# Moving four modulation pieces from the norm stage into the output-projection stage: ring order, PE fillers and ScalarE row copies

A Trainium2 kernel in raw Bass, reviewed for correctness before it was run.

## The reference

~~~python
import math
import jax, jax.numpy as jnp
from jax import lax
import numpy as np
D_MODEL = 1024
BATCH = 1
SEQ = 256
DEPTH = 2
GRID_W = 64
CTX_LEN = 256
Q_BLOCK = 128
EPS = 1e-6
ROPE_BASE = 10000.0
N_MOD = 6
SC_WIDTH = D_MODEL // 2
SC_IN = 3 * SC_WIDTH
SC_KERNEL = 3
MLA_V = 128
MLA_NOPE = 128
MLA_ROPE = 64
MLA_HEADS = (D_MODEL - SC_WIDTH) // MLA_V
MLA_Q_RANK = 3 * D_MODEL // 8
MLA_KV_RANK = D_MODEL // 4
EVEN_IN = SC_IN + MLA_Q_RANK + MLA_KV_RANK + MLA_ROPE
MLA_SCALE = (MLA_NOPE + MLA_ROPE) ** -0.5
DIFF_WIDTH = 3 * D_MODEL // 4
DIFF_HEAD = 64
DIFF_HEADS = DIFF_WIDTH // (2 * DIFF_HEAD)
DIFF_SCALE = DIFF_HEAD ** -0.5
FNET_WIDTH = D_MODEL - DIFF_WIDTH
FNET_GROUPS = 4
FNET_GROUP_DIM = FNET_WIDTH // FNET_GROUPS
ODD_IN = 3 * DIFF_WIDTH + FNET_WIDTH
D_FF = ((8 * D_MODEL // 3 + 127) // 128) * 128
N_EXPERTS = 8
TOP_K = 2
kernel_name = 'hybrid_diffusion_conv_mla_diffattn_fnet_moe'
def _rms_norm(x, g):
    xf = x.astype(jnp.float32)
    y = xf * lax.rsqrt(jnp.mean(xf * xf, axis=-1, keepdims=True) + EPS)
    return (y * g.astype(jnp.float32)).astype(x.dtype)
def _ada(cond, w, b):
    m = (jax.nn.silu(cond) @ w + b)[:, None, :]
    return jnp.split(m, N_MOD, axis=-1)
def _modulate(h, shift, scale):
    return h * (1 + scale) + shift
def _axial_rope(rows, rot_dim):
    row = jnp.repeat(jnp.arange(rows, dtype=jnp.float32), GRID_W)
    col = jnp.tile(jnp.arange(GRID_W, dtype=jnp.float32), rows)
    n_freq = rot_dim // 4
    inv = ROPE_BASE ** (-jnp.arange(n_freq, dtype=jnp.float32) / n_freq)
    ang = jnp.concatenate([row[:, None] * inv, col[:, None] * inv], axis=-1)
    return jnp.cos(ang), jnp.sin(ang)
def _apply_rope(x, rope):
    cos, sin = rope
    shape = (1, x.shape[1]) + (1,) * (x.ndim - 3) + (cos.shape[-1],)
    cos, sin = cos.reshape(shape), sin.reshape(shape)
    x1, x2 = jnp.split(x.astype(jnp.float32), 2, axis=-1)
    return jnp.concatenate([x1 * cos - x2 * sin, x1 * sin + x2 * cos], axis=-1).astype(x.dtype)
def _map_query_blocks(fn, q):
    B, T = q.shape[:2]
    nb = T // Q_BLOCK
    qb = jnp.moveaxis(q.reshape((B, nb, Q_BLOCK) + q.shape[2:]), 1, 0)
    out = lax.map(fn, qb)
    return jnp.moveaxis(out, 0, 1).reshape((B, T) + out.shape[3:])
def _swiglu(h, wg, wu, wd):
    return (jax.nn.silu(h @ wg) * (h @ wu)) @ wd
def _moe(h, router_w, w_gate, w_up, w_down):
    logits = (h @ router_w).astype(jnp.float32)
    top_v, top_i = lax.top_k(logits, TOP_K)
    top_w = jax.nn.softmax(top_v, axis=-1)
    gates = jnp.einsum('btk,btke->bte', top_w, jax.nn.one_hot(top_i, N_EXPERTS, dtype=jnp.float32)).astype(h.dtype)
    out = jnp.zeros_like(h)
    for e in range(N_EXPERTS):
        out = out + gates[..., e:e + 1] * _swiglu(h, w_gate[e], w_up[e], w_down[e])
    return out
def _short_conv(z, conv_w):
    b_gate, c_gate, u = jnp.split(z, 3, axis=-1)
    u = c_gate * u
    conv = lax.conv_general_dilated(u, conv_w[:, None, :], window_strides=(1,), padding=((SC_KERNEL // 2, SC_KERNEL // 2),),
                                    dimension_numbers=('NWC', 'WIO', 'NWC'), feature_group_count=SC_WIDTH)
    return b_gate * conv
def _mla_q(zq, q_norm_g, w_uq, rope):
    B, T = zq.shape[:2]
    q = (_rms_norm(zq, q_norm_g) @ w_uq).reshape(B, T, MLA_HEADS, MLA_NOPE + MLA_ROPE)
    q_nope, q_pe = q[..., :MLA_NOPE], q[..., MLA_NOPE:]
    if rope is not None:
        q_pe = _apply_rope(q_pe, rope)
    return jnp.concatenate([q_nope, q_pe], axis=-1)
def _mla_kv(zkv, kv_norm_g, w_ukv, rope):
    B, T = zkv.shape[:2]
    kv = (_rms_norm(zkv[..., :MLA_KV_RANK], kv_norm_g) @ w_ukv).reshape(B, T, MLA_HEADS, MLA_NOPE + MLA_V)
    k_nope, v = kv[..., :MLA_NOPE], kv[..., MLA_NOPE:]
    k_pe = zkv[..., MLA_KV_RANK:][:, :, None, :]
    if rope is not None:
        k_pe = _apply_rope(k_pe, rope)
    k = jnp.concatenate([k_nope, jnp.broadcast_to(k_pe, (B, T, MLA_HEADS, MLA_ROPE))], axis=-1)
    return k, v
def _mla_block(qb, k, v):
    s = jnp.einsum('bqhd,bkhd->bhqk', qb, k).astype(jnp.float32) * MLA_SCALE
    p = jax.nn.softmax(s, axis=-1).astype(v.dtype)
    return jnp.einsum('bhqk,bkhd->bqhd', p, v)
def _even_mixer(h, hc, rope, w_in, conv_w, q_norm_g, w_uq, kv_norm_g, w_ukv, w_out, need_ctx):
    B, T, _ = h.shape
    z = h @ w_in
    a_lat = _short_conv(z[..., :SC_IN], conv_w)
    q_lat = _mla_q(z[..., SC_IN:SC_IN + MLA_Q_RANK], q_norm_g, w_uq, rope)
    k_lat, v_lat = _mla_kv(z[..., SC_IN + MLA_Q_RANK:], kv_norm_g, w_ukv, rope)
    if need_ctx:
        zc = hc @ w_in
        k_ctx, v_ctx = _mla_kv(zc[..., SC_IN + MLA_Q_RANK:], kv_norm_g, w_ukv, None)
    else:
        k_ctx, v_ctx = _mla_kv(hc @ w_in[:, SC_IN + MLA_Q_RANK:], kv_norm_g, w_ukv, None)
    k_all = jnp.concatenate([k_ctx, k_lat], axis=1)
    v_all = jnp.concatenate([v_ctx, v_lat], axis=1)
    b_lat = _map_query_blocks(lambda qb: _mla_block(qb, k_all, v_all), q_lat)
    y = jnp.concatenate([a_lat, b_lat.reshape(B, T, -1)], axis=-1) @ w_out
    yc = None
    if need_ctx:
        L = hc.shape[1]
        a_ctx = _short_conv(zc[..., :SC_IN], conv_w)
        q_ctx = _mla_q(zc[..., SC_IN:SC_IN + MLA_Q_RANK], q_norm_g, w_uq, None)
        b_ctx = _map_query_blocks(lambda qb: _mla_block(qb, k_ctx, v_ctx), q_ctx)
        yc = jnp.concatenate([a_ctx, b_ctx.reshape(hc.shape[0], L, -1)], axis=-1) @ w_out
    return y, yc
def _diff_q(zq, rope):
    B, T = zq.shape[:2]
    q = zq.reshape(B, T, DIFF_HEADS, 2, DIFF_HEAD)
    return q if rope is None else _apply_rope(q, rope)
def _diff_kv(zkv, rope):
    B, T = zkv.shape[:2]
    k = zkv[..., :DIFF_WIDTH].reshape(B, T, DIFF_HEADS, 2, DIFF_HEAD)
    if rope is not None:
        k = _apply_rope(k, rope)
    v = zkv[..., DIFF_WIDTH:].reshape(B, T, DIFF_HEADS, 2 * DIFF_HEAD)
    return k, v
def _diff_block(qb, k, v, lam, subln_g, lam_init):
    s = jnp.einsum('bqhmd,bkhmd->bhmqk', qb, k).astype(jnp.float32) * DIFF_SCALE
    p = jax.nn.softmax(s, axis=-1)
    a = (p[:, :, 0] - lam * p[:, :, 1]).astype(v.dtype)
    o = jnp.einsum('bhqk,bkhe->bqhe', a, v)
    return _rms_norm(o, subln_g) * (1.0 - lam_init)
def _fourier(f):
    B, T, _ = f.shape
    g = f.reshape(B, T, FNET_GROUPS, FNET_GROUP_DIM).astype(jnp.float32)
    y = jnp.fft.fftn(g, axes=(1, 3), norm='ortho').real
    return y.reshape(B, T, FNET_WIDTH).astype(f.dtype)
def _odd_mixer(h, hc, rope, w_in, lam_p, subln_g, w_out, lam_init, need_ctx):
    B, T, _ = h.shape
    lp = lam_p.astype(jnp.float32)
    lam = jnp.exp(jnp.sum(lp[0] * lp[1])) - jnp.exp(jnp.sum(lp[2] * lp[3])) + lam_init
    z = h @ w_in
    q_lat = _diff_q(z[..., :DIFF_WIDTH], rope)
    k_lat, v_lat = _diff_kv(z[..., DIFF_WIDTH:3 * DIFF_WIDTH], rope)
    if need_ctx:
        zc = hc @ w_in
        k_ctx, v_ctx = _diff_kv(zc[..., DIFF_WIDTH:3 * DIFF_WIDTH], None)
    else:
        k_ctx, v_ctx = _diff_kv(hc @ w_in[:, DIFF_WIDTH:3 * DIFF_WIDTH], None)
    k_all = jnp.concatenate([k_ctx, k_lat], axis=1)
    v_all = jnp.concatenate([v_ctx, v_lat], axis=1)
    c_lat = _map_query_blocks(lambda qb: _diff_block(qb, k_all, v_all, lam, subln_g, lam_init), q_lat)
    d_lat = _fourier(z[..., 3 * DIFF_WIDTH:])
    y = jnp.concatenate([c_lat.reshape(B, T, DIFF_WIDTH), d_lat], axis=-1) @ w_out
    yc = None
    if need_ctx:
        L = hc.shape[1]
        q_ctx = _diff_q(zc[..., :DIFF_WIDTH], None)
        c_ctx_out = _map_query_blocks(lambda qb: _diff_block(qb, k_ctx, v_ctx, lam, subln_g, lam_init), q_ctx)
        d_ctx = _fourier(zc[..., 3 * DIFF_WIDTH:])
        yc = jnp.concatenate([c_ctx_out.reshape(hc.shape[0], L, DIFF_WIDTH), d_ctx], axis=-1) @ w_out
    return y, yc
def setup_inputs(seed: int = 0) -> dict:
    key = jax.random.key(seed)
    ks = iter(list(jax.random.split(key, 32)))
    ne, no = (DEPTH + 1) // 2, DEPTH // 2
    D, F, E = D_MODEL, D_FF, N_EXPERTS
    def nrm(shape, std):
        return std * jax.random.normal(next(ks), shape, jnp.float32)
    def gain(shape):
        return 1.0 + nrm(shape, 0.02)
    return {
        'x': nrm((BATCH, SEQ, D), 1.0),
        'c': nrm((BATCH, D), 1.0),
        'ctx': nrm((BATCH, CTX_LEN, D), 1.0),
        'c_ctx': nrm((D,), 1.0),
        'ev_mod_w': nrm((ne, D, N_MOD * D), 0.5 * D ** -0.5),
        'ev_mod_b': nrm((ne, N_MOD * D), 0.02),
        'ev_norm_g': gain((ne, 4, D)),
        'ev_w_in': nrm((ne, D, EVEN_IN), D ** -0.5),
        'ev_conv_w': nrm((ne, SC_KERNEL, SC_WIDTH), SC_KERNEL ** -0.5),
        'ev_q_norm_g': gain((ne, MLA_Q_RANK)),
        'ev_w_uq': nrm((ne, MLA_Q_RANK, MLA_HEADS * (MLA_NOPE + MLA_ROPE)), MLA_Q_RANK ** -0.5),
        'ev_kv_norm_g': gain((ne, MLA_KV_RANK)),
        'ev_w_ukv': nrm((ne, MLA_KV_RANK, MLA_HEADS * (MLA_NOPE + MLA_V)), MLA_KV_RANK ** -0.5),
        'ev_w_out': nrm((ne, D, D), D ** -0.5),
        'ev_ffn_gate': nrm((ne, D, F), D ** -0.5),
        'ev_ffn_up': nrm((ne, D, F), D ** -0.5),
        'ev_ffn_down': nrm((ne, F, D), F ** -0.5),
        'od_mod_w': nrm((no, D, N_MOD * D), 0.5 * D ** -0.5),
        'od_mod_b': nrm((no, N_MOD * D), 0.02),
        'od_norm_g': gain((no, 4, D)),
        'od_w_in': nrm((no, D, ODD_IN), D ** -0.5),
        'od_lambda': nrm((no, 4, DIFF_HEAD), 0.1),
        'od_subln_g': gain((no, 2 * DIFF_HEAD)),
        'od_w_out': nrm((no, D, D), D ** -0.5),
        'od_router': nrm((no, D, E), D ** -0.5),
        'od_exp_gate': nrm((no, E, D, F), D ** -0.5),
        'od_exp_up': nrm((no, E, D, F), D ** -0.5),
        'od_exp_down': nrm((no, E, F, D), F ** -0.5),
    }
def reference(x, c, ctx, c_ctx, ev_mod_w, ev_mod_b, ev_norm_g, ev_w_in, ev_conv_w, ev_q_norm_g, ev_w_uq,
              ev_kv_norm_g, ev_w_ukv, ev_w_out, ev_ffn_gate, ev_ffn_up, ev_ffn_down, od_mod_w, od_mod_b,
              od_norm_g, od_w_in, od_lambda, od_subln_g, od_w_out, od_router, od_exp_gate, od_exp_up, od_exp_down):
    rows = x.shape[1] // GRID_W
    rope_mla = _axial_rope(rows, MLA_ROPE)
    rope_diff = _axial_rope(rows, DIFF_HEAD)
    c_ctx_row = c_ctx[None, :]
    for i in range(DEPTH):
        j = i // 2
        even = i % 2 == 0
        need_ctx = i < DEPTH - 1
        if even:
            mod_w, mod_b, norm_g = ev_mod_w[j], ev_mod_b[j], ev_norm_g[j]
            ffn = lambda t: _swiglu(t, ev_ffn_gate[j], ev_ffn_up[j], ev_ffn_down[j])
        else:
            mod_w, mod_b, norm_g = od_mod_w[j], od_mod_b[j], od_norm_g[j]
            ffn = lambda t: _moe(t, od_router[j], od_exp_gate[j], od_exp_up[j], od_exp_down[j])
        sh1, sc1, g1, sh2, sc2, g2 = _ada(c, mod_w, mod_b)
        csh1, csc1, cg1, csh2, csc2, cg2 = _ada(c_ctx_row, mod_w, mod_b)
        h = _modulate(_rms_norm(x, norm_g[0]), sh1, sc1)
        hc = _modulate(_rms_norm(ctx, norm_g[0]), csh1, csc1)
        if even:
            y, yc = _even_mixer(h, hc, rope_mla, ev_w_in[j], ev_conv_w[j], ev_q_norm_g[j], ev_w_uq[j],
                                ev_kv_norm_g[j], ev_w_ukv[j], ev_w_out[j], need_ctx)
        else:
            lam_init = 0.8 - 0.6 * math.exp(-0.3 * i)
            y, yc = _odd_mixer(h, hc, rope_diff, od_w_in[j], od_lambda[j], od_subln_g[j], od_w_out[j],
                               lam_init, need_ctx)
        x = x + g1 * _rms_norm(y, norm_g[1])
        h2 = _modulate(_rms_norm(x, norm_g[2]), sh2, sc2)
        x = x + g2 * _rms_norm(ffn(h2), norm_g[3])
        if need_ctx:
            ctx = ctx + cg1 * _rms_norm(yc, norm_g[1])
            hc2 = _modulate(_rms_norm(ctx, norm_g[2]), csh2, csc2)
            ctx = ctx + cg2 * _rms_norm(ffn(hc2), norm_g[3])
    return x
_drawn_inputs = setup_inputs
def setup_inputs(seed=0):
    import zlib
    import numpy as np
    out = dict(_drawn_inputs(seed))
    spreads = {}
    factors = {'ev_q_norm_g': 4.879, 'ev_kv_norm_g': 7.227, 'od_subln_g': 4.159}
    for name, (base, spread) in spreads.items():
        noise = np.random.default_rng([zlib.crc32(name.encode()), seed]).standard_normal(out[name].shape)
        drawn = base * np.exp(spread * noise) if base else spread * noise
        out[name] = __import__('jax').numpy.asarray(drawn.astype(out[name].dtype))
    for name, factor in factors.items():
        out[name] = (out[name] * factor).astype(out[name].dtype)
    return out
~~~

## The kernel before

This version passed the check below.

Parts that the change does not touch are left out, as marked.

~~~python
import math
from contextlib import ExitStack
import concourse.bass as bass
import numpy as np
from concourse import mybir
ALU = mybir.AluOpType
ACT = mybir.ActivationFunctionType
AX = mybir.AxisListType
F32 = mybir.dt.float32
F32R = mybir.dt.float32r
I32 = mybir.dt.int32
P = 128
D = 1024
KD = D // P
TL = 256
T = 512
FF = 2816
NF = FF // P
NE = 8
EPS = 1e-6
HEADS = 4
QR, KVR = 3, 2
MLA_SCALE = (128 + 64) ** -0.5
DH = 6
DIFF_SCALE = 64 ** -0.5
LAM_INIT = 0.8 - 0.6 * math.exp(-0.3)
LN_EXP = "natural_log_exp_and_others"
PIECE = 2048
N_MOD = 48
MOD_FIRST, MOD_WIN = 8, 18
WIN = 9
S_WOUT, S_GU, S_DOWN, S_OIN, S_OOUT, S_MOE = 57, 61, 83, 94, 104, 108
PER_EXPERT = 33
AHEAD = 3
MOD_LAYER0 = 24
M_WOUT, M_GU, M_DOWN, M_OIN, M_OOUT, MAIN = 9, 13, 35, 46, 56, 60
MOE_STREAM = 2 + NE * PER_EXPERT + AHEAD
EARLY_SLOTS = 3
OIN_COLUMNS = (0, 1, 2, 9, 3, 4, 5, 6, 7, 8)
SLOTS = 11
SPLITS = 3
def s_win(p):
    return MOD_FIRST + 3 * p
def s_mod(n):
    if n < MOD_FIRST:
        return n
    m = n - MOD_FIRST
    return MOD_FIRST + 3 * (m // 2) + 1 + m % 2 if m < MOD_WIN else MOD_FIRST + WIN + MOD_WIN + m - MOD_WIN
def s_main(i):
    if M_OIN <= i < M_OOUT:
        i = M_OIN + OIN_COLUMNS[i - M_OIN]
    return s_win(i) if i < WIN else S_WOUT + i - WIN
NORM_MODS, ATT_MODS, GAP_MODS = 16, 35, 40
def ring_order():
    mods = lambda a, b: [("mod", n) for n in range(a, b)]
    main = lambda a, b: [("main", i) for i in range(a, b)]
    return (mods(0, MOD_FIRST - 2) + main(0, 1) + mods(MOD_FIRST - 2, MOD_FIRST) + main(1, WIN) + mods(MOD_FIRST, NORM_MODS) + main(M_WOUT, M_WOUT + 3)
            + mods(NORM_MODS, ATT_MODS) + main(M_WOUT + 3, M_GU + 2) + mods(ATT_MODS, GAP_MODS) + main(M_GU + 2, M_OIN + 2)
            + mods(GAP_MODS, GAP_MODS + 5) + main(M_OIN + 2, M_OIN + 3) + mods(GAP_MODS + 5, GAP_MODS + 6) + main(M_OIN + 3, M_OIN + 4)
            + mods(GAP_MODS + 6, N_MOD) + main(M_OIN + 4, MAIN))
OIN_F, OIN_K, OIN_V, OIN = 3, 4, 7, 10
RING = ring_order()
RING_AT = {e: p for p, e in enumerate(RING)}
VEC = {}
_at = 0
for _n, _w in (("cond", 16), ("mod_b0", 96), ("mod_b1", 96), ("norm0", 64), ("norm1", 64), ("conv", 12),
               ("qn", QR), ("kvn", KVR), ("subln", 1), ("lam", 4), ("router", 64)):
    VEC[_n] = (_at, _w)
    _at += _w
NVEC = _at
N_E1, N_Q, N_KV, N_EYL, N_EYC, N_E2L, N_E2C, N_EFL, N_EFC, N_O1L, N_O1C, N_OY, N_O2 = range(13)
LATENT, CONTEXT, ALL = (0, TL), (TL, T), (0, T)
NORM_DIM = {N_Q: QR * P, N_KV: KVR * P}
NORM_COLS = {N_EYL: LATENT, N_E2L: LATENT, N_EYC: CONTEXT, N_E2C: CONTEXT, N_EFL: LATENT, N_EFC: CONTEXT, N_O1L: LATENT,
             N_O1C: CONTEXT, N_OY: LATENT, N_O2: LATENT}
NORM_BANK = {N_EYC: 5, N_E2C: 5, N_EFC: 5, N_O1C: 5}
def each(n, count=KD):
    return [(n, k) for k in range(count)]
OUT_UNITS = [(0, 0), (0, 1), (1, 0), (2, 0), (3, 0), (1, 1), (2, 1), (3, 1)]
GU_UNITS = [(m, h) for h in range(2) for m in range(3)]
EY = (N_EYL, N_EYC)
SQ_ORDER = (each(N_E1) + each(N_Q, QR) + each(N_KV, KVR) + [(EY[h], p) for p, h in OUT_UNITS[:6]] + each(N_E2L)[:6]
            + [(N_EYC, 2)] + each(N_E2L)[6:] + [(N_EYC, 3)] + each(N_E2C) + each(N_EFL) + each(N_EFC)
            + each(N_O1L) + each(N_O1C) + each(N_OY) + each(N_O2))
T_ORDER = (each(N_E1) + each(N_Q, QR) + each(N_KV, KVR) + each(N_EYL)
           + [e for k in range(KD) for e in ((N_E2L, k), (N_EYC, k))] + each(N_E2C)
           + each(N_EFL) + each(N_EFC)[:2] + each(N_O1L) + each(N_EFC)[2:] + each(N_O1C) + each(N_OY))
ROOTS = [N_E1, N_Q, N_KV, N_EYL, N_E2L, N_EYC, N_E2C, N_EFL, N_EFC, N_O1L, N_O1C, N_OY, N_O2]
SQ_AT, T_AT, ROOT_AT = ({e: i for i, e in enumerate(order)} for order in (SQ_ORDER, T_ORDER, ROOTS))
RES_BEFORE = {N_E1: 0, N_EYL: 0, N_EYC: KD, N_E2L: KD, N_E2C: 2 * KD, N_EFL: 2 * KD, N_EFC: 3 * KD,
              N_O1L: 3 * KD, N_O1C: 4 * KD, N_OY: 4 * KD, N_O2: 5 * KD}
MOD_BEFORE = {N_E1: 0, N_E2L: KD, N_E2C: 2 * KD, N_O1L: 3 * KD, N_O1C: 4 * KD}
MOD_H_BEFORE = {N_E1: 0, N_E2L: 2 * KD, N_E2C: 3 * KD, N_O1L: 4 * KD, N_O1C: 5 * KD}
def cols_of(n):
    return slice(*NORM_COLS.get(n, ALL))
def halves_of(n):
    lo, hi = NORM_COLS.get(n, ALL)
    return range(lo // TL, hi // TL)
def bank_of(n):
    return NORM_BANK.get(n, 4)
def last_sq(n):
    return 1 + max(i for e, i in SQ_AT.items() if e[0] == n)
def rinv_free(n):
    lo, hi = NORM_COLS.get(n, ALL)
    older = [p for p in ROOTS[:ROOT_AT[n]] if NORM_COLS.get(p, ALL)[0] < hi and lo < NORM_COLS.get(p, ALL)[1]]
    return max([0] + [i + 1 for e, i in T_AT.items() if e[0] in older])
def sums_free(n):
    older = [ROOT_AT[p] + 1 for p in ROOTS[:ROOT_AT[n]] if bank_of(p) == bank_of(n)]
    return max([0] + older)
EVACS = ([("w", p) for p in range(WIN)] + [("o", u) for u in range(8)] + [("gu", u) for u in range(6)]
         + [("g", m) for m in range(3, NF)] + [("i", p) for p in range(10)] + [("t", p) for p in range(4)])
EVAC_AT = {e: i for i, e in enumerate(EVACS)}
def evac_by(e):
# ... lines 114 to 125 left out
def main_evac(i):
    for kind, first, count in (("w", 0, WIN), ("g", M_GU, NF), ("i", M_OIN, 10), ("t", M_OOUT, 4)):
        if first <= i < first + count:
            return (kind, i - first)
# ... lines 130 to 135 left out
ORDER = expert_order()
HEAD_SUMS = (0, 1, 5)
GATHER = ORDER.index(("gu", 10, 1))
LAST_ORDER = [o for o in ORDER if o[0] == "d" or o[1]]
TURN = {q: (g + 1) % 11 for q, (kind, g, _) in enumerate(ORDER) if kind == "d" and g != 8}
TURN[GATHER - 1] = 9
LAST_TURN = {q: g for q, g in TURN.items() if q <= GATHER}
LAST_TURN[GATHER + 1] = 10
PIECES = NE * PER_EXPERT
SLOTS_OF = 2 * P
OUT_BANKS, TURN_BANKS = (0, 1, 2, 6), (3, 4, 5, 7)
def build(nc, x_d, vec_d, cst_d, rope_d, dft_d, uq_d, ukv_d, w_d, out_d):
    sent = nc.dram_tensor("sent", (NE * SLOTS_OF, D), F32).ap()
    back = nc.dram_tensor("back", (NE * SLOTS_OF, D), F32).ap()
    with ExitStack() as ctx:
        def sb(name, shape, dt=F32):
            return ctx.enter_context(nc.sbuf_tensor(name, shape, dt))
        sems = {}
        def sem(name):
            if name not in sems:
                sems[name] = ctx.enter_context(nc.semaphore(name))
            return sems[name]
        ps = ctx.enter_context(nc.psum_tensor("ps", [P, 8, 512], F32))
# ... lines 159 to 206 left out
        mod_row_at = [area(2048, 2, 256), area(8192, 2, 256)]
        mod_row = lambda n: mod_row_at[0 if n < NORM_MODS else 1][:, n % 2, :]
        pick_rows = small[:, 92:94]
        y_e = area(0, KD, T)
# ... lines 211 to 260 left out
        SENT = 4
# ... lines 262 to 281 left out
        def _(sp):
            sp.dma_start(vec[:, :], vec_d).then_inc(vecs_loaded, 16)
            for p, (kind, i) in enumerate(RING):
                if p == 2:
                    sp.dma_start(x[:, :, :], x_d).then_inc(x_loaded, 16)
                    sp.dma_start(cst[:, :, :], cst_d).then_inc(sem("cst_loaded"), 16)
                if (kind, i) == ("main", 3):
                    sp.dma_start(rope[:, :, :], rope_d).then_inc(sem("rope_loaded"), 16)
                    sp.wait_ge(mod_lo, KD)
# ... lines 291 to 296 left out
                    sp.dma_start(ukv, ukv_d).then_inc(sem("ukv_loaded"), 16)
                if (kind, i) == ("main", M_OIN + 5):
                    sp.wait_ge(sem("y2_used"), 1)
                    sp.dma_start(dftc, dft_d[:, 0:256]).then_inc(sem("dftc_loaded"), 16)
                    sp.dma_start(dftt, dft_d[:, 256:1280].rearrange("p (a b) -> p a b", a=4)).then_inc(sem("dftt_loaded"), 16)
                if p >= EARLY_SLOTS:
                    before, j = RING[p - EARLY_SLOTS]
                    if before == "main":
                        sp.wait_ge(w_lo, j + 1)
                    else:
                        sp.wait_ge(mod_used, j + 1)
                src = s_main(i) if kind == "main" else s_mod(i)
                sp.dma_start(slot(p % EARLY_SLOTS), w_d[src]).then_inc(landed[p % EARLY_SLOTS], 16)
            still_used = (EARLY_SLOTS, SLOTS - 1, SLOTS - 2)
# ... lines 311 to 347 left out
        def _(act):
# ... lines 349 to 354 left out
            def split(upto):
                while done[0] <= min(upto, MAIN - 1):
                    s = done[0]
                    act.wait_ge(*ring_landed("main", s))
                    if s == WIN - 1:
                        act.wait_ge(sem("key_doubled"), 1)
                    if s >= SPLITS:
                        act.wait_ge(w_used, s - SPLITS + 1)
                    for h in range(2):
                        act.activation(wh[:, s % SPLITS, half(h)], slot(ring_slot("main", s))[:, half(h)], ACT.Copy
                                       ).then_inc(w_hi, 1)
                    done[0] += 1
            squared = [0]
            def square(n, k, src):
# ... lines 369 to 373 left out
                W = int(np.prod(src.shape[1:]))
# ... lines 375 to 404 left out
            act.preload_act_table_set(LN_EXP)
            def rows(n):
                act.wait_ge(mod_used, n + 1)
                if n >= 2:
                    act.wait_ge(sem("mod_cols"), n - 1)
                act.activation(mod_row(n), ps[:, 6 + n % 2, 0:256], ACT.Copy).then_inc(sem("mod_rows"), 1)
            rows(0)
            rows(1)
            act.wait_ge(x_loaded, 16)
            squares(N_E1, lambda k: x[:, k, :])
            act.wait_ge(sem("lam_sums"), 1)
            act.activation(small[:, 2:4], ps[:, 5, 0:2], ACT.Exp).then_inc(sem("lam_exp"), 1)
            act.wait_ge(consts_set, 1)
            rows(2)
            root(N_E1)
            for n in range(3, MOD_FIRST - 2):
                rows(n)
            split(0)
            for n in range(MOD_FIRST - 2, MOD_FIRST):
                rows(n)
            act.wait_ge(scales_ready, 1)
            for k in range(KD):
# ... lines 427 to 441 left out
            root(N_Q)
            rows(MOD_FIRST)
            rows(MOD_FIRST + 1)
            for c in range(HEADS):
                act.wait_ge(sem("conv_ready"), c + 1)
                act.activation(ah[:, c, :], b_gate[:, c, :], ACT.Copy).then_inc(sem("conv_hi"), 1)
            root(N_KV)
            for n in range(MOD_FIRST + 2, NORM_MODS):
                rows(n)
            dsts = ([q_nope[:, h, :] for h in range(HEADS)] + [q_pe[:, g, :] for g in range(HEADS // 2)]
                    + [k_nope[:, h, :] for h in range(HEADS)] + [v_e[:, t, :] for t in range(4)])
            for n, dst in enumerate(dsts):
                if n % 4 == 3 and n < 12:
                    split(M_WOUT + n // 4)
                act.wait_ge(sem("proj_ps"), n + 1)
                if n == 0:
                    act.wait_ge(sem("conv_lo"), HEADS)
                act.activation(dst, ps[:, n % 4, :], ACT.Copy).then_inc(sem("proj_ready"), 1)
            def attention(name, units, exp, out):
                s_ = lambda k: sem(f"{name}_{k}")
                for i in range(len(units) + 3):
                    if i < len(units):
                        act.wait_ge(s_("negmax"), i + 1)
                        if i >= 2:
                            act.wait_ge(s_("turned"), i - 1)
                        exp(i).then_inc(s_("exp"), 1)
                    if 2 <= i <= len(units) + 1:
                        u = i - 2
                        n = units[u][2]
                        act.wait_ge(s_("turned"), u + 1)
                        if u >= 2:
                            act.wait_ge(s_("pv"), u - 1)
                        pt, bank = (pt_e, 2) if name == "mla" else (pt_o, 4)
                        act.activation(pt[:, u % 2, 0:n], ps[:, bank + u % 2, 0:n], ACT.Copy).then_inc(s_("pt"), 1)
                    if i >= 3:
                        act.wait_ge(s_("pv"), i - 2)
                        out(i - 3)
                    if name == "mla":
                        rows(NORM_MODS + i)
            units = mla_units()
            def exp_e(i):
                n = units[i][2]
                return act.activation(pr_e[:, i % 2, 0:n], ps[:, i % 2, 0:n], ACT.Exp, bias=small[:, 16 + i:17 + i],
                                      scale=MLA_SCALE, accum_out=small[:, 32 + i:33 + i])
            def out_e(u):
                h, j, _, _ = units[u]
                act.activation(ah[:, HEADS + h, j * P:(j + 1) * P], ps[:, 4 + u % 2, 0:P], ACT.Copy
                               ).then_inc(sem("mla_ohi"), 1)
            attention("mla", units, exp_e, out_e)
            def out_unit(u):
                p, h = OUT_UNITS[u]
                if h:
                    act.wait_ge(w_used, M_WOUT + p + 1)
                else:
                    act.wait_ge(sem("half_used"), p + 1)
                square(EY[h], p, ps[:, u % 4, :])
                act.activation(y_e[:, 2 * p:2 * p + 2, h * TL:(h + 1) * TL], ps[:, u % 4, :].rearrange("p (a b) -> p a b", a=2),
                               ACT.Copy).then_inc(evac_act, 1)
            def stream_square(n, k):
                act.wait_ge(res_done, RES_BEFORE[n] - KD + k + 1)
                square(n, k, x[:, k, cols_of(n)])
            def gu_half(u):
                m, h = GU_UNITS[u]
                if h:
                    act.wait_ge(w_used, M_GU + m + 1)
                else:
                    act.wait_ge(sem("half_used"), 4 + m + 1)
                if u >= 2:
                    act.wait_ge(evac_dve, evacs(("gu", u - 2), "dve"))
                act.activation(tmp[u % 2][:, TL:T], ps[:, (8 + u) % 4, 0:TL], ACT.Silu).then_inc(sem("silu"), 1)
            modulate_e2 = lambda n, k: modulate(n, 0, 2, 24, k, tmp[k % 2][:, 0:TL])
            out_unit(0)
            out_unit(1)
            split(M_WOUT + 3)
            for u in range(2, 5):
                out_unit(u)
            root(N_EYL)
            out_unit(5)
            for k in range(6):
                stream_square(N_E2L, k)
                if k == 3:
                    split(M_GU)
            out_unit(6)
            for k in range(6, KD):
                stream_square(N_E2L, k)
            root(N_E2L)
            split(M_GU + 1)
            out_unit(7)
            rows(ATT_MODS)
            root(N_EYC)
            rows(ATT_MODS + 1)
            for k in range(KD):
                modulate_e2(N_E2L, k)
                stream_square(N_E2C, k)
                if k in (0, 2, 4):
                    rows(ATT_MODS + 2 + k // 2)
            split(M_GU + 2)
            root(N_E2C)
            for k in range(KD):
                modulate_e2(N_E2C, k)
                if k in (3, 6):
                    gu_half(k // 3 - 1)
            for u in range(2, 6):
                gu_half(u)
                if u >= 3:
                    split(M_GU + u)
            def hidden_hi(f):
                if f >= 2:
                    if f % 2 == 0:
                        act.wait_ge(sem("f_used"), f // 2)
                    else:
                        act.wait_ge(w_used, M_DOWN + (f - 1) // 2)
                act.wait_ge(evac_dve, evacs(hidden_evac(f), "dve"))
                act.activation(sh[:, f % 2, :], hid[:, f, :], ACT.Copy).then_inc(sem("hid_hi"), 1)
            for m in range(3, NF):
                s = M_GU + m
                split(s + 2)
                if m == NF - 1:
                    hidden_hi(0)
                    hidden_hi(1)
                act.wait_ge(w_used, s + 1)
                act.wait_ge(evac_dve, evacs(("g", m - 2) if m >= 5 else ("gu", 8 - m), "dve"))
                act.activation(tmp[m % 2], ps[:, 2 * (m % 2), :], ACT.Silu).then_inc(sem("silu"), 1)
            act.preload_act_table_set(LN_EXP)
            for d in range(NF // 2):
                split(M_DOWN + d + 2)
                if d + 1 < NF // 2:
                    hidden_hi(2 * d + 2)
                    hidden_hi(2 * d + 3)
            act.wait_ge(w_used, M_DOWN + NF // 2)
            act.wait_ge(sem("hid_lo"), NF)
            def sub_square(k, half):
                n = N_EFC if half else N_EFL
                if half or k >= 4:
                    act.wait_ge(sem("y2_dve"), (3, 3, 4, 4, 1, 1, 2, 2)[k])
                    square(n, k, y2_e[:, k, cols_of(n)])
                else:
                    square(n, k, ps[:, k, cols_of(n)])
            def next_square(n, k):
                act.wait_ge(res_done, RES_BEFORE[n] - KD + k + 1)
                square(n, k, x[:, k, cols_of(n)])
            def project(p):
                act.wait_ge(w_used, M_OIN + p + 1)
                bank = evac_banks(("i", p))[0]
                if p == OIN_F:
                    act.activation(f_o[:, :, :], ps[:, bank:bank + 2, 0:TL], ACT.Copy).then_inc(evac_act, 1)
                elif p >= OIN_V:
                    c = (p - OIN_V) * 256
                    act.activation(v_o[:, :, c:c + 256],
                                   ps[:, bank:bank + 2, :].rearrange("p b (t n) -> p (b t) n", t=2),
                                   ACT.Copy).then_inc(evac_act, 1)
# ... lines 593 to 601 left out
            root(N_EFL)
            rows(GAP_MODS)
            for k in range(2, KD):
                sub_square(k, 1)
# ... lines 606 to 609 left out
            root(N_O1L)
            rows(GAP_MODS + 1)
            for k in range(KD):
                modulate(N_O1L, 1, 0, 0, k, tmp[k % 2])
                if k in (0, 4, 7):
                    rows(GAP_MODS + 2 + (k + 1) // 4)
            split(M_OIN + 2)
            project(0)
            rows(GAP_MODS + 5)
            for k in range(4):
                next_square(N_O1C, k)
            split(M_OIN + 3)
            for k in range(4, KD):
                next_square(N_O1C, k)
                if k == 5:
                    project(1)
                    rows(GAP_MODS + 6)
            root(N_O1C)
            for k in range(KD):
                modulate(N_O1C, 1, 0, 0, k, tmp[k % 2])
                if k == 3:
                    project(2)
                    rows(N_MOD - 1)
                    split(M_OIN + 4)
            project(OIN_F)
            for p in range(OIN_K, OIN):
                split(M_OIN + p + 1)
                if p == 9:
                    act.wait_ge(sem("four_ps"), 1)
                    act.activation(mid[:, :, :].rearrange("p a b -> p (a b)"),
                                   ps[:, 6:8, :].rearrange("p a b -> p (a b)"), ACT.Copy).then_inc(sem("four_mid"), 1)
                project(p)
            split(M_OIN + OIN + 1)
            act.wait_ge(sem("four_ps"), 2)
            act.activation(ah[:, 6:8, 0:TL], ps[:, 6, :].rearrange("p (a b) -> p a b", a=2), ACT.Copy
# ... lines 645 to 718 left out
            def experts(no):
                at = Pass(no)
                def split_next(e, j):
                    J = at.J + j
# ... lines 723 to 778 left out
        def _(dve):
# ... lines 780 to 785 left out
            def split(upto):
                while done[0] <= min(upto, MAIN - 1):
                    s = done[0]
                    for h in range(2):
                        dve.wait_ge(w_hi, 2 * s + h + 1)
                        ins = dve.tensor_tensor(wl[:, s % SPLITS, half(h)], slot(ring_slot("main", s))[:, half(h)],
                                                wh[:, s % SPLITS, half(h)].bitcast(F32), ALU.subtract)
                    ins.then_inc(w_lo, 1)
# ... lines 794 to 829 left out
            def residual(n, src, layer, which):
                inverse(n)
                W = len(halves_of(n))
# ... lines 833 to 940 left out
            rotate(k_pe[:, None, 0:TL], ps[:, 5, None, 0:TL], P, sem("rope_done"), 0, 1)
            split(M_WOUT + 2)
            dve.wait_ge(sem("rope_ps"), 2)
            rotate(q_pe[:, :, 0:TL], ps[:, 4, :].rearrange("p (h t) -> p h t", h=2), P, sem("rope_done"), 1, 2)
# ... lines 945 to 977 left out
            attention("mla", units, MLA_SCALE, scaled_e, out_e)
            dve.wait_ge(sem("mod_cols"), ATT_MODS)
            take_modulation(0, MOD_FIRST, MOD_LAYER0)
            link(scale_post(0, 1, 16))
            link(scale_pre(0, 2, 32))
            scale_post(0, 3, 40).then_inc(scales_ready, 1)
            split(M_WOUT + 3)
            dve.wait_ge(evac_act, evacs(("o", 4), "act"))
            residual(N_EYL, lambda k: y_e[:, k, 0:TL], 0, 1)
            split(M_GU + 1)
            inverse(N_E2L)
            for k in range(KD + 1):
# ... lines 990 to 1006 left out
            def beside(k):
                if k in (4, 7):
                    gu_half((k - 4) // 3)
            split(M_GU + 2)
            modulate(N_E2C, beside)
            for u in range(2, 6):
                gu_half(u)
                if u >= 3:
                    split(M_GU + u)
            dve.wait_ge(sem("mod_cols"), GAP_MODS)
            take_modulation(1, 0, GAP_MODS - MOD_LAYER0)
            link(scale_pre(1, 0, 8))
            link(scale_post(1, 1, 16))
# ... lines 1020 to 1028 left out
            for m in range(3, NF):
                s = M_GU + m
                split(s + 2)
                if m == NF - 1:
# ... lines 1033 to 1063 left out
            sub_residual(N_EFC, range(2, 4))
            split(M_OIN + 2)
            sub_residual(N_EFC, range(4, KD))
            dve.wait_ge(res_done, 4 * KD)
            dve.memset(small[:, 9:10], 0.0).then_inc(sem("y2_used"), 1)
            split(M_OIN + 3)
            def beside(k):
                if k == 4:
                    split(M_OIN + 4)
            modulate(N_O1C, beside)
            dve.wait_ge(sem("mod_cols"), N_MOD)
            take_modulation(1, GAP_MODS - MOD_LAYER0, N_MOD - MOD_LAYER0)
            link(scale_pre(1, 2, 32))
            scale_post(1, 3, 40).then_inc(sem("last_scales"), 1)
            for p in range(OIN_F, OIN):
                split(M_OIN + p + 2)
                if p == 5:
                    dve.wait_ge(sem("shift_logits"), 1)
# ... lines 1082 to 1208 left out
            def experts(no):
                at = Pass(no)
                def split_next(e, j):
                    J = at.J + j
# ... lines 1213 to 1283 left out
        def _(pool):
            pool.wait_ge(*ring_landed("main", WIN - 1))
            last = slot(ring_slot("main", WIN - 1)).rearrange("p (k c) -> p k c", k=KD)
            pool.tensor_copy(last[:, :, 192:256], last[:, :, 128:192]).then_inc(sem("key_doubled"), 1)
            pool.wait_ge(evac_dve, evacs(("gu", 0), "dve"))
            pool.memset(zeros, 0.0).then_inc(sem("zeros_set"), 1)
            pool.wait_ge(sem("zeros_set"), 1)
            for n in range(2 * NE):
                pool.dma_start(sent[n * P:(n + 1) * P, :], zeros).then_inc(sem("rows_cleared"), 16)
                pool.dma_start(back[n * P:(n + 1) * P, :], zeros).then_inc(sem("rows_cleared"), 16)
            rows = lambda c: bass.IndirectOffsetOnAxis(ap=rows_of[:, c:c + 1], axis=0)
            pool.wait_ge(sem("rows_ready"), 1)
            pool.wait_ge(sem("tok_f32"), len(tok_parts))
            pool.wait_ge(sem("rows_cleared"), 16 * 4 * NE)
            for c in range(SENT):
                pool.indirect_dma_start(sent[:, :], rows(c), tok[:, c % 2, :], None).then_inc(sem("rows_moved"), 16)
            pool.wait_ge(sem("rows_moved"), 16 * SENT)
            def keep(e, at):
# ... lines 1302 to 1321 left out
            def fetch_rows():
                for c in range(4):
                    pool.indirect_dma_start((first_row, last_row)[c // 2][:, c % 2, :], None, back[:, :], rows(c)
                                            ).then_inc(sem("rows_back"), 16)
            pool.wait_ge(sem("count_ready"), 1)
# ... lines 1327 to 1339 left out
        def _(pe):
# ... lines 1341 to 1345 left out
            def sum_square(n, k, parts=1, first=None, last=None):
# ... lines 1347 to 1351 left out
                W = cols.stop - cols.start
# ... lines 1353 to 1362 left out
            def out_pieces(first, W, n, ready=None):
# ... lines 1364 to 1367 left out
                sum_squares(n, (6, 7))
            def mod_piece(n):
                pe.wait_ge(*ring_landed("mod", n))
                if n >= 2:
# ... lines 1372 to 1428 left out
            pe.wait_ge(cond_ready, 1)
            mod_piece(0)
            mod_piece(1)
            pe.wait_ge(sem("cst_loaded"), 16)
            pe.wait_ge(sem("lam_prod"), 1)
# ... lines 1434 to 1437 left out
            for n in range(2, MOD_FIRST):
                mod_cols(n - 1)
                mod_piece(n)
            mod_cols(MOD_FIRST - 1)
            for p in range(WIN):
                piece(p, T, (lambda k: pe.wait_ge(mod_lo, k + 1)) if p == 0 else None)
            sum_squares(N_Q, range(QR))
            mod_piece(MOD_FIRST)
            mod_piece(MOD_FIRST + 1)
            mod_cols(MOD_FIRST)
            sum_squares(N_KV, range(KVR))
            def filler(n):
                mod_piece(n)
                mod_cols(n - 1)
            for n in range(MOD_FIRST + 2, NORM_MODS):
                filler(n)
            mod_cols(NORM_MODS - 1)
            jobs = []
            for h in range(HEADS):
# ... lines 1457 to 1470 left out
            for n, parts in enumerate(jobs):
# ... lines 1472 to 1478 left out
                if n == 9:
                    pe.wait_ge(root_ready, ROOT_AT[N_KV] + 1)
                    pe.matmul(ps[:, 4, :], rot, q_pe[:, :, 0:TL], start=True, stop=True).then_inc(sem("rope_ps"), 1)
            def attention(name, units, scores, pv, pr, filler):
                s_ = lambda k: sem(f"{name}_{k}")
                tb, ob = (2, 4) if name == "mla" else (4, 6)
                pt = pt_e if name == "mla" else pt_o
                for i in range(len(units) + 3):
                    if i < len(units):
                        if i >= 2:
                            pe.wait_ge(s_("exp"), i - 1)
                        scores(i).then_inc(s_("scores"), 1)
                    filler(i)
                    if 2 <= i <= len(units) + 1:
                        u = i - 2
                        pe.wait_ge(s_("probs"), u + 1)
                        if u >= 2:
                            pe.wait_ge(s_("pt"), u - 1)
                        for b in range(units[u][2] // P):
                            mm = pe.transpose(ps[:, tb + u % 2, b * P:(b + 1) * P], pr(u, b), ident)
                        mm.then_inc(s_("turned"), 1)
                    if i >= 3:
                        u = i - 3
                        pe.wait_ge(s_("pt"), u + 1)
                        if u >= 2:
                            pe.wait_ge(s_("out"), u - 1)
                        nb = units[u][2] // P
                        for b in range(nb):
                            mm = pe.matmul(ps[:, ob + u % 2, 0:P], pv(u, b), pt[:, u % 2, b * P:(b + 1) * P],
                                           start=(b == 0), stop=(b == nb - 1))
                        mm.then_inc(s_("pv"), 1)
            units = mla_units()
            pe.wait_ge(sem("proj_ready"), len(jobs))
            pe.wait_ge(sem("rope_done"), 2)
            def unit_filler(i):
                mod_piece(NORM_MODS + i)
                if i:
                    mod_cols(NORM_MODS + i - 1)
            def scores_e(i):
                h, j, n, k0 = units[i]
                pe.matmul(ps[:, i % 2, 0:n], q_nope[:, h, j * P:(j + 1) * P], k_nope[:, h, k0:k0 + n], start=True, stop=False)
                r = slice(64 * (h % 2), 64 * (h % 2) + 64)
                return pe.matmul(ps[:, i % 2, 0:n], q_pe[r, h // 2, j * P:(j + 1) * P], k_pe[r, k0:k0 + n],
                                 start=False, stop=True)
            attention("mla", units, scores_e,
                      lambda u, b: v_e[:, units[u][3] // P + b, units[u][0] * P:(units[u][0] + 1) * P],
                      lambda u, b: pr_e[:, u % 2, b * P:(b + 1) * P], unit_filler)
            mod_cols(ATT_MODS - 1)
            pe.wait_ge(sem("mla_out"), len(units))
            pe.wait_ge(sem("mla_pt"), len(units))
            unit_sum = lambda u: (lambda: sum_square(EY[OUT_UNITS[u][1]], OUT_UNITS[u][0], 2))
            stream_sum = lambda k: (lambda: sum_square(N_E2L, k))
            beside = {1: {(0, 5): unit_sum(0)}, 2: {(0, 5): unit_sum(1)}, 3: {(0, 5): unit_sum(2)}, 4: {(0, 5): unit_sum(3)},
                      5: {(0, 4): unit_sum(4)},
                      6: {(0, 2): unit_sum(5), (0, 4): stream_sum(0), (0, 7): stream_sum(1), (1, 2): stream_sum(2),
                          (1, 5): stream_sum(3)},
                      7: {(0, 1): stream_sum(4), (0, 4): stream_sum(5), (0, 7): unit_sum(6), (1, 2): stream_sum(6),
                          (1, 5): stream_sum(7)}}
            for u, (p, h) in enumerate(OUT_UNITS):
                pe.wait_ge(w_lo, M_WOUT + p + 1)
                claim(("o", u))
                half_piece(M_WOUT + p, u % 4, h, between=beside.get(u, {}))
            mod_piece(ATT_MODS)
            filler(ATT_MODS + 1)
            unit_sum(7)()
            filler(ATT_MODS + 2)
            def context_sum(k):
                sum_square(N_E2C, k - 1)
                if k in (1, 3):
                    filler(ATT_MODS + 3 + k // 2)
                if k == 6:
                    mod_cols(GAP_MODS - 1)
            for u, (m, h) in enumerate(GU_UNITS):
                pe.wait_ge(w_lo, M_GU + m + 1)
                claim(("gu", u))
                half_piece(M_GU + m, (8 + u) % 4, h,
                           (lambda k: pe.wait_ge(mod_lo, MOD_BEFORE[(N_E2L, N_E2C)[h]] + k + 1)) if m == 0 else None,
                           {(1, k): (lambda k=k: context_sum(k)) for k in range(1, KD)} if u == 0 else {})
                if u == 0:
                    sum_square(N_E2C, KD - 1)
            for m in range(3, NF):
                piece(M_GU + m, T)
            pe.wait_ge(evac_dve, evacs(("g", NF - 2), "dve"))
            still_read = evac_banks(("g", NF - 1))
            for f in range(NF):
                s = M_DOWN + f // 2
                if f % 2 == 0:
                    pe.wait_ge(w_lo, s + 1)
                pe.wait_ge(sem("hid_lo"), f + 1)
                for m in [m for m in range(KD) if m not in still_read] + list(still_read):
                    if f == 0 and m == still_read[0]:
                        pe.wait_ge(evac_dve, evacs(("g", NF - 1), "dve"))
                    at = (f % 2) * D + m * P
                    mm = mm3(ps[:, m, :], wh[:, s % SPLITS, at:at + P], wl[:, s % SPLITS, at:at + P],
                             sh[:, f % 2, :], sl[:, f % 2, :], f == 0, f == NF - 1)
                mm.then_inc(w_used if f % 2 else sem("f_used"), 1)
            pe.wait_ge(sem("y2_dve"), 1)
            sum_squares(N_EFL)
            sum_squares(N_EFC, range(2))
            pe.wait_ge(sem("y2_dve"), 2)
            mod_piece(GAP_MODS)
            sum_squares(N_EFC, range(2, KD))
            sum_squares(N_O1L)
            filler(GAP_MODS + 1)
            filler(GAP_MODS + 2)
            pe.wait_ge(sem("y2_dve"), 4)
            def turn(t):
                src = q_o[:, 2 * t:2 * t + 2, :] if t < 3 else k_o[:, 2 * t - 6:2 * t - 4, 0:TL]
                pe.wait_ge(evac_act, evacs(("i", t if t < 3 else t - 3 + OIN_K), "act"))
                if t >= 2:
                    pe.wait_ge(sem("orope_done"), t - 1)
                else:
                    pe.wait_ge(root_ready, ROOT_AT[N_O1C] + 1)
                pe.matmul(ps[:, 4 + (t + 1) % 2, :], rot, src, start=True, stop=True).then_inc(sem("orope_ps"), 1)
            def latent_chunk(k):
                pe.wait_ge(mod_lo, MOD_BEFORE[N_O1L] + k + 1)
                if k in (2, 5):
                    filler(GAP_MODS + 2 + (k + 1) // 3)
            def context_sum(k):
                if 2 <= k < 6:
                    sum_square(N_O1C, k + 2)
            def context_chunk(k):
                pe.wait_ge(mod_lo, MOD_BEFORE[N_O1C] + k + 1)
            for p in range(OIN):
                piece(M_OIN + p, T if OIN_K <= p < OIN_V else TL, {0: latent_chunk, 2: context_sum, OIN_K: context_chunk}.get(p), tokens=p >= OIN_V)
                if p == 1:
                    sum_squares(N_O1C, range(4))
                if p < 3:
                    filler(GAP_MODS + 5 + p)
                if p == 3:
                    mod_cols(N_MOD - 1)
# ... lines 1610 to 1700 left out
            def experts(no):
# ... lines 1702 to 1725 left out
                def body(e, order, turn):
                    for q, (kind, g, half) in enumerate(order):
                        J = at.J + 2 + q
# ... lines 1729 to 1823 left out
def kernel(x, c, ctx, c_ctx, ev_mod_w, ev_mod_b, ev_norm_g, ev_w_in, ev_conv_w, ev_q_norm_g, ev_w_uq,
# ... lines 1825 to 1828 left out
    A = np.asarray
# ... lines 1830 to 1859 left out
    for e in range(NE):
        both = np.stack([gate[e].reshape(D, NF, P), up[e].reshape(D, NF, P)], 2)
        both = both.reshape(2, 4, P, 11, 512).transpose(3, 0, 2, 1, 4).reshape(11, 2, P, PIECE)
        rows = _rows(down[e])
        own = pieces[2 + e * PER_EXPERT:2 + (e + 1) * PER_EXPERT]
        for q, (kind, g, half) in enumerate(ORDER):
            if kind == "d":
                own[q] = rows[g]
            elif g:
                own[q] = both[g, half]
# ... lines 1870 to 1877 left out
    aps = [nc.dram_tensor(n, v.shape, mybir.dt.from_np(v.dtype), kind="ExternalInput").ap() for n, v in arrays.items()]
    out = nc.dram_tensor("out", (P, KD, TL), F32, kind="ExternalOutput").ap()
# ... lines 1880 to 1883 left out
~~~

## The change

The change moves where the modulation weight pieces are streamed and multiplied. The norm stage keeps four fewer, attention still carries nineteen, and a new group of four (31 to 34) runs between the even layer's output-projection units. The weight ring, the PE fillers and the ScalarE `rows` calls are reordered together, and `OUT_MODS` takes over the old role of `ATT_MODS` after that stage. The aim is to shorten the norm stage and use slack around the output projection, with the arithmetic unchanged.

~~~diff
--- before.py
+++ after.py
@@ -49,14 +49,15 @@
 def s_main(i):
     if M_OIN <= i < M_OOUT:
         i = M_OIN + OIN_COLUMNS[i - M_OIN]
     return s_win(i) if i < WIN else S_WOUT + i - WIN
-NORM_MODS, ATT_MODS, GAP_MODS = 16, 35, 40
+NORM_MODS, ATT_MODS, OUT_MODS, GAP_MODS = 12, 31, 35, 40
 def ring_order():
     mods = lambda a, b: [("mod", n) for n in range(a, b)]
     main = lambda a, b: [("main", i) for i in range(a, b)]
     return (mods(0, MOD_FIRST - 2) + main(0, 1) + mods(MOD_FIRST - 2, MOD_FIRST) + main(1, WIN) + mods(MOD_FIRST, NORM_MODS) + main(M_WOUT, M_WOUT + 3)
-            + mods(NORM_MODS, ATT_MODS) + main(M_WOUT + 3, M_GU + 2) + mods(ATT_MODS, GAP_MODS) + main(M_GU + 2, M_OIN + 2)
+            + mods(NORM_MODS, ATT_MODS) + main(M_WOUT + 3, M_GU) + mods(ATT_MODS, ATT_MODS + 2) + main(M_GU, M_GU + 1)
+            + mods(ATT_MODS + 2, OUT_MODS) + main(M_GU + 1, M_GU + 2) + mods(OUT_MODS, GAP_MODS) + main(M_GU + 2, M_OIN + 2)
             + mods(GAP_MODS, GAP_MODS + 5) + main(M_OIN + 2, M_OIN + 3) + mods(GAP_MODS + 5, GAP_MODS + 6) + main(M_OIN + 3, M_OIN + 4)
             + mods(GAP_MODS + 6, N_MOD) + main(M_OIN + 4, MAIN))
 OIN_F, OIN_K, OIN_V, OIN = 3, 4, 7, 10
 RING = ring_order()
@@ -514,10 +515,12 @@
             out_unit(1)
             split(M_WOUT + 3)
             for u in range(2, 5):
                 out_unit(u)
+                rows(ATT_MODS + u - 2)
             root(N_EYL)
             out_unit(5)
+            rows(OUT_MODS - 1)
             for k in range(6):
                 stream_square(N_E2L, k)
                 if k == 3:
                     split(M_GU)
@@ -526,16 +529,16 @@
                 stream_square(N_E2L, k)
             root(N_E2L)
             split(M_GU + 1)
             out_unit(7)
-            rows(ATT_MODS)
+            rows(OUT_MODS)
             root(N_EYC)
-            rows(ATT_MODS + 1)
+            rows(OUT_MODS + 1)
             for k in range(KD):
                 modulate_e2(N_E2L, k)
                 stream_square(N_E2C, k)
                 if k in (0, 2, 4):
-                    rows(ATT_MODS + 2 + k // 2)
+                    rows(OUT_MODS + 2 + k // 2)
             split(M_GU + 2)
             root(N_E2C)
             for k in range(KD):
                 modulate_e2(N_E2C, k)
@@ -1537,16 +1540,20 @@
             for u, (p, h) in enumerate(OUT_UNITS):
                 pe.wait_ge(w_lo, M_WOUT + p + 1)
                 claim(("o", u))
                 half_piece(M_WOUT + p, u % 4, h, between=beside.get(u, {}))
-            mod_piece(ATT_MODS)
-            filler(ATT_MODS + 1)
+                if u == 2:
+                    mod_piece(ATT_MODS)
+                if 3 <= u <= 5:
+                    filler(ATT_MODS + u - 2)
+            filler(OUT_MODS)
+            filler(OUT_MODS + 1)
             unit_sum(7)()
-            filler(ATT_MODS + 2)
+            filler(OUT_MODS + 2)
             def context_sum(k):
                 sum_square(N_E2C, k - 1)
                 if k in (1, 3):
-                    filler(ATT_MODS + 3 + k // 2)
+                    filler(OUT_MODS + 3 + k // 2)
                 if k == 6:
                     mod_cols(GAP_MODS - 1)
             for u, (m, h) in enumerate(GU_UNITS):
                 pe.wait_ge(w_lo, M_GU + m + 1)
~~~

## The check

The check is the build for the chip, then a run in the instruction-level simulator with its race detector on. The run must end, and the outputs must be finite and agree with the reference within bounds. The ways it can end:

A. it passes
B. a data race: two accesses to the same memory (SBUF, PSUM or DRAM) that nothing orders, a PSUM bank conflict among them
C. a semaphore race: a wait that different increments can meet, or an increment or clear that is not ordered with a wait and can change what the wait sees
D. deadlock or hang: instructions wait on each other for ever, whether the build finds the cycle, the simulator stops, or the run times out
E. NaN or inf turns up in an output or on the way
F. wrong values: finite, but they differ from the reference by more than the check allows
G. a read of memory that was never written or still holds another tile's data, or an access out of bounds
H. the build refuses the kernel: no space, an operand or instruction that the hardware rules do not allow, or a check of the builder such as low-precision accumulation
I. the chip stops the program with an error

## The review, before the run

**Counts.** Attention runs `len(units) + 3` = 19 steps, and 31 − 12 = 19, so `rows(NORM_MODS + i)` and `unit_filler` cover 12 to 30. `mod_cols(ATT_MODS - 1)` closes 30. Then `mod_piece(31)` follows u = 2, fillers 32, 33 and 34 follow u = 3, 4 and 5, and `filler(OUT_MODS)` does piece 35 and columns 34. ACT copies 31 to 33 after units 2 to 4, 34 after unit 5, and 35 onward as before. Every piece, row and column appears once and in order.

**Ring, three slots.** The tail is m29, m30, M12, m31, m32, M13, m33, m34, M14, m35, m36.
- m31 needs m29 used and m32 needs m30.
- M13 needs `w_lo` 13, which comes from ACT `split(12)` before unit 2 and the DVE split after it.
- m33 needs m31 (PE after u = 2), and m34 needs m32.
- M14 needs `w_lo` 14, from the splits around the residual.
- m35 needs m33, m36 needs m34, and m37 needs `w_lo` 15.

No cycle was found. Earlier, m12 to m14 wait for M9 to M11, as m16 to m18 did before.

**ACT against PE.** `rows(31)` waits for `mod_piece(31)`, which PE issues before u = 3. `mod_cols(31)` waits for `rows(31)`, which follows `out_unit(2)`. Each `out_unit` squares before its row copy, so `unit_sum` is never behind a row that PE has yet to produce. `root(N_EYL)` needs `unit_sum(4)` in u = 5, and `rows(33)` in front of it is met after u = 4. Safe.

**Row buffers.** Rows 12 to 15 move to `area(8192, 2, 256)`, first written at attention step 0, where row 16 used to be. Reuse is held by `mod_cols` ≥ n − 1. Rows 0 to 11 leave the `y_e` overlap earlier than before.

**Values.** DVE takes pieces 8 to 23 at `mod_cols` ≥ 31, and 31 covers 24. Later takes at 40 and 48 are unchanged.

**PSUM banks 6 and 7: least trusted.** Rows use `ps[:, 6 + n % 2, 0:256]`. The column results must outlive attention, which occupies banks 0 to 5, so they can only sit in the rest of banks 6 and 7. The exact address is in elided lines.

DVE reads them with `dve.wait_ge(sem("mod_cols"), ATT_MODS)` followed by `take_modulation(0, MOD_FIRST, MOD_LAYER0)`.

Before the change that wait was 35, and PE's next write to these banks was `mod_piece(35)` after u = 7. Units from u = 4 on need `w_lo` ≥ 13. DVE posts that in `split(M_WOUT + 3)`, after the read, so the read was ordered before the write.

Now the wait is 31, and PE writes bank 7 with `mod_piece(31)` right after u = 2. What PE has waited for by then, besides `mla_pt` and `root_ready`, which ACT posts and which do not depend on this DVE read:
- `mla_out` 16, posted before the DVE read;
- `w_lo` ≥ 11 for p = 1, posted before attention;
- claims on banks 0 to 2 and ACT squares, neither of which depends on this DVE read;
- `landed` for m31, which needs only m29 used;
- the row reuse wait, met by `rows(29)` or `rows(30)`.

None follows `take_modulation`. `mod_piece(32)` and `mod_cols(31)` after u = 3 need only `w_lo` ≥ 12, also from before attention. The first edge back from DVE is u = 4, too late.

So a DVE read of banks 6 and 7 and PE writes to the same banks have no order between them. The columns differ, so values survive. The Trainium skill's PSUM page says a TensorE write and a VectorE access to one bank and quadrant collide even at disjoint columns. In practice the read should finish during units 0 to 2, so only a check of ordering by bank would report it. An elided wait in `mod_piece` could also close it.

**Numerics.** Matmuls and operands are the same. Start flags clear written-bits, not the column data.

Chances: A 33, B 56, C 2, D 5, E 1, F 1, G 1, H 1, I 0.

Forecast: B

## The result

The version failed with a data race.

~~~text
PsumBankConflict: PSUM bank conflict (core 0): PE WRITE(ps) and the earlier DVE READ(ps) both use PSUM bank 7, partitions 0-31, and nothing orders them: the earlier instruction is DVE instruction #176 and engine PE is only synchronized with DVE instructions through #174. Two engines may not access one 2048-byte PSUM bank within the same 32-partition quadrant at the same time, reads included and whether or not their bytes overlap (here partitions 0-127 on DVE and 0-31 on PE): the bank is one single-ported RAM per partition and the hardware does not arbitrate. On trn2 the NEFF runs to completion and NRT reports TRAINIUM_NC_ERROR_TYPE_PSUM_COLLISION (NRT_EXEC_COMPLETED_WITH_ERR, code 1004), a colliding read can return corrupted data and a colliding Activation or DVE write is mostly dropped; measured for every pairing of a PE write, an Activation read or write and a DVE read or write in one block, clean across quadrants and across banks. Order the two with a semaphore wait, or put them on different banks. (neuron-cc's scheduler fences such pairs, in a pass concourse does not run; Tile serializes the accesses to each PSUM bank.)
Prior Instruction I-3813 : DVE TensorTensor wait:S[dve_chain]>=55 out=[dt.float32@mod0_set+36:[[96, 128], [8, 8], [1, 4]]] in=[dt.float32@ps_set+3856:[[4096, 128], [1, 32]], dt.float32@vec_set+52:[[422, 128], [8, 8], [1, 4]]] op=AluOpType.add  update:S[dve_chain]++1
Current Instruction I-7345 :  PE Matmult wait:S[mod_rows]>=30 out=[dt.float32@ps_set+3584:[[4096, 32], [1, 256]]] in=[dt.float32@raw_set+4096:[[22528, 128], [1, 256]], dt.float32@raw_set+21760:[[22528, 128], [1, 32]]] start_tensor_calc=True stop_tensor_calc=False tile_size=(128, 32) tile_position=(0, 0) 
~~~

## The repair

A later version passed the same check. Against the failing version:

~~~diff
--- before.py
+++ after.py
@@ -1536,18 +1536,19 @@
                       6: {(0, 2): unit_sum(5), (0, 4): stream_sum(0), (0, 7): stream_sum(1), (1, 2): stream_sum(2),
                           (1, 5): stream_sum(3)},
                       7: {(0, 1): stream_sum(4), (0, 4): stream_sum(5), (0, 7): unit_sum(6), (1, 2): stream_sum(6),
                           (1, 5): stream_sum(7)}}
             for u, (p, h) in enumerate(OUT_UNITS):
                 pe.wait_ge(w_lo, M_WOUT + p + 1)
                 claim(("o", u))
                 half_piece(M_WOUT + p, u % 4, h, between=beside.get(u, {}))
                 if u == 2:
+                    pe.wait_ge(scales_ready, 2)
                     mod_piece(ATT_MODS)
                 if 3 <= u <= 5:
                     filler(ATT_MODS + u - 2)
             filler(OUT_MODS)
             filler(OUT_MODS + 1)
             unit_sum(7)()
             filler(OUT_MODS + 2)
             def context_sum(k):
                 sum_square(N_E2C, k - 1)
~~~

## Why

**The fault.** The lines at fault are `if u == 2:` / `mod_piece(ATT_MODS)` in PE's loop over `OUT_UNITS`. They bring a write to PSUM bank 7 forward, to before the first point at which PE is ordered behind VectorE's read of the modulation columns in that bank.

**The PE instruction.**
- Its output starts at element 3584 = 7 × 512, which is bank 7, columns 0 to 255.
- That fits `ps[:, 6 + n % 2, 0:256]` for odd n.
- It waits for `mod_rows` ≥ 30. `rows(0)` to `rows(29)` make 30 increments, and as far as the row copies go, bank 7 is free for piece 31 once row 29 has been copied.
- So it is `mod_piece(31)`, and 31 is the new `ATT_MODS`.

**The VectorE instruction.**
- It reads 32 elements from 3856 = 3584 + 272, which is bank 7, columns 272 to 303.
- It adds `vec` at 52, which is 36 past the start of `mod_b0` at 16, in eight groups of four.
- At four values a piece, that is the odd pieces 9, 11, ..., 23.
- This is the bank 7 half of `take_modulation(0, MOD_FIRST, MOD_LAYER0)`.

**The missing order.** VectorE starts that read after `dve.wait_ge(sem("mod_cols"), ATT_MODS)`, which PE satisfies with `mod_cols(ATT_MODS - 1)` at the end of attention. That orders the read after PE's column writes. Nothing orders PE's next write after the read.

After attention PE waits for `mla_out`, `mla_pt`, `mod_rows` and `w_lo`, besides its claims, square sums and ring slots. The `w_lo` values for u = 0, 1 and 2 are 10, 10 and 11, all posted before attention, as is 12 for u = 3. The first value posted after `take_modulation` is 13, from VectorE's `split(M_WOUT + 3)`, and PE waits for it only at u = 4. The message agrees: PE is synchronised with VectorE through #174, and the read is #176.

**Why the earlier version passed.** There the first such write after attention was `mod_piece(35)`, also bank 7, issued after u = 7. By then PE had waited for `w_lo` 13 at u = 4, and so stood behind the read.

**The repair.** It adds one line, `pe.wait_ge(scales_ready, 2)`, in front of `mod_piece(ATT_MODS)`. The increment it waits for is on `scale_post(0, 3, 40).then_inc(scales_ready, 1)`, which follows `take_modulation` in VectorE's program. The message shows the read itself waiting on and incrementing `dve_chain`, which points to these operations being chained.

PE works in program order, so the wait also covers piece 32, the fillers and the column writes after them. It cannot close a cycle through `mod_cols`, since PE posts count 31 before the unit loop. This is a real ordering edge, not a way to quiet the checker, and the version with it passed.

**What is not involved.** The ring order, the new `NORM_MODS`, the ScalarE `rows` calls and the `OUT_MODS` renaming are untouched by the repair and are in the passing version.

**Not settled.** The evidence does not say what #174 and #175 are. It does not show whether the write to bank 6 by piece 32 would also have been reported, or what time the new wait costs. The body of `link` is left out, so the chain up to `scale_post` is inferred from the read's own semaphore fields and the passing run.

## On a chip

It could do harm: the Trainium skill's PSUM page says a TensorE write and a VectorE read in one bank and quadrant collide even at disjoint columns, which gives status 1004 and, in most cases, wrong data in the read, here the modulation values. No run shows whether the two would meet in time. PE has three half-pieces to do first, but nothing in the failing code prevents it.

## The review in hindsight

The review was right, and it named the very pair the tool reported: `take_modulation` reading on VectorE and `mod_piece(31)` writing bank 7 after u = 2. The deciding step was listing what PE had waited for by then and giving each `w_lo` wait a number. That showed that 13, at u = 4, was the first edge back from VectorE posted after the read. Comparing this with the old first write, `mod_piece(35)` after u = 7, explained why the earlier version was clean.

It also placed the column results in the rest of banks 6 and 7 without seeing their address. The message's offset 3856 confirms that for bank 7.

One sentence is flawed: "The columns differ, so values survive." Disjoint columns protect the stored bytes but not a colliding read, and the next sentence of the review cites the rule that makes it so.

## What to carry to other kernels

When a PSUM write is moved earlier in an engine's program, find the semaphore edge that used to place it after the last access to that bank by another engine, and check that the new position still lies behind that edge. Such an edge may be incidental, as here, where a weight-split count happened to be posted after the read. Count PSUM by bank and quadrant, not by column: a staging area and a result area in one bank and quadrant need a semaphore order, direct or through other waits, between the reader of one and the writer of the other when these are different engines.
